# A change to a kernel

A Trainium2 kernel in Tile for eight cores. Each change is traced through the code before it is run; then its result is given, and at the end why.

## The inputs

From the reference program:

~~~python
D_MODEL = 1024
BATCH = 1
SEQ = 2048
DEPTH = 1
CHUNK = 64
POOL_WIDTH = D_MODEL // 2
POOL_WINDOWS = (2, 4, 8, 16)
N_POOL_GROUPS = len(POOL_WINDOWS)
POOL_GROUP = POOL_WIDTH // N_POOL_GROUPS
SB_WIDTH = D_MODEL - POOL_WIDTH
SB_HEAD_DIM = 64
SB_HEADS = SB_WIDTH // SB_HEAD_DIM
Q_BLOCK = 128
D_FF = 4 * D_MODEL
PLE_DIM = 256
IN_WIDTH = POOL_WIDTH + 3 * SB_WIDTH
EPS = 1e-6
kernel_name = "hybrid_pool_stickbreaking_block"
_drawn_inputs = setup_float32
def setup_float32(seed: int = 0) -> dict:
    key = jax.random.key(0)
    ks = jax.random.split(key, 20)
    f32 = jnp.float32
    def nrm(k, shape, fan_in):
        return jax.random.normal(k, shape, f32) * (fan_in ** -0.5)
    def gain(k, shape):
        return 1.0 + 0.05 * jax.random.normal(k, shape, f32)
    return {
        "x": jax.random.normal(ks[0], (BATCH, SEQ, D_MODEL), f32),
        "p": jax.random.normal(ks[1], (DEPTH, BATCH, SEQ, PLE_DIM), f32),
        "g_mix_pre": gain(ks[2], (DEPTH, D_MODEL)),
        "w_in": nrm(ks[3], (DEPTH, D_MODEL, IN_WIDTH), D_MODEL),
        "w_pool": nrm(ks[4], (DEPTH, N_POOL_GROUPS, POOL_GROUP, POOL_GROUP), POOL_GROUP),
        "pool_scale": gain(ks[5], (DEPTH, POOL_WIDTH)),
        "g_sb": gain(ks[6], (DEPTH, SB_WIDTH)),
        "w_out": nrm(ks[7], (DEPTH, D_MODEL, D_MODEL), D_MODEL),
        "g_mix_post": gain(ks[8], (DEPTH, D_MODEL)),
        "g_mlp_pre": gain(ks[9], (DEPTH, D_MODEL)),
        "w_up": nrm(ks[10], (DEPTH, D_MODEL, D_FF), D_MODEL),
        "w_down": nrm(ks[11], (DEPTH, D_FF, D_MODEL), D_FF),
        "g_mlp_post": gain(ks[12], (DEPTH, D_MODEL)),
        "w_ple_gate": nrm(ks[13], (DEPTH, D_MODEL, D_MODEL), D_MODEL),
        "w_ple_proj": nrm(ks[14], (DEPTH, PLE_DIM, D_MODEL), PLE_DIM),
        "g_ple": gain(ks[15], (DEPTH, D_MODEL)),
    }
def setup_float32(seed=0):
    import zlib
    import numpy as np
    out = dict(_drawn_inputs(seed))
    spreads = {}
    factors = {}
    for name, (base, spread) in spreads.items():
        noise = np.random.default_rng([zlib.crc32(name.encode()), seed]).standard_normal(out[name].shape)
        drawn = base * np.exp(spread * noise) if base else spread * noise
        out[name] = __import__('jax').numpy.asarray(drawn.astype(out[name].dtype))
    for name, factor in factors.items():
        out[name] = (out[name] * factor).astype(out[name].dtype)
    return out
def setup_inputs():
    return {k: jnp.asarray(v).astype(jnp.bfloat16) for k, v in setup_float32(0).items()}
~~~

## The kernel

This version passes the check below.

~~~python
import numpy as np
import ml_dtypes
import concourse.bass as bass
from concourse import mybir
BF = mybir.dt.bfloat16
F32 = mybir.dt.float32
AF = mybir.ActivationFunctionType
ALU = mybir.AluOpType
GROUPS = [list(range(8))]
EPS = 1e-6
WINDOWS = (2, 4, 8, 16)
def input_shard_spec():
    return {}
def _tables():
    stat = np.zeros((128, 256), np.float32)
    stat[:, :128] = np.eye(128)
    t = np.arange(128)
    stat[:, 128:] = np.where(t[None, :] < t[:, None], 0.0, -30000.0)
    i = np.arange(128)
    own = np.zeros((8, 128, 4, 128), np.float32)
    halo = np.zeros((8, 32, 2, 4, 128), np.float32)
    d = i[None, :] - i[:, None]
    hd = i[None, :] - (np.arange(16)[:, None] - 16)
    for r in range(8):
        for g, w in enumerate(WINDOWS):
            cnt = np.minimum(128 * r + i + 1, w)[None, :]
            own[r, :, g] = np.where((d >= 0) & (d < w), 1.0 / cnt, 0.0) - (d == 0)
            if r > 0:
                halo[r, :16, 0, g] = np.where(hd < w, 1.0 / w, 0.0)
            halo[r, 16:, 1, g] = np.where(hd < w, 1.0 / w, 0.0)
    bf = ml_dtypes.bfloat16
    return stat.astype(bf), own.reshape(8, 128, 512).astype(bf), halo.reshape(8, 32, 1024).astype(bf)
class Value:
    def __init__(self, *slots):
        self.slots, self.writers, self.users = slots, [], []
class Op:
    __slots__ = ("eng", "dur", "fn", "deps", "succ", "lat", "alloc", "vals", "rank", "level", "i", "start", "end", "inst")
class Plan:
    SYNC = 0.13
    WAIT = {"PE": 0.2, "ACT": 0.5, "DVE": 0.5, "POOL": 0.5, "DMA": 0.6}
    GREEDY = ("mm", "hn", "h2T", "tmp", "gs")
    def __init__(self, capacity, now, free):
        self.cap, self.now, self.free, self.ops, self.line = dict(capacity), now, dict(free), [], {}
        self.level = 0.0
    def op(self, eng, dur, fn, r=(), w=(), lat=0.0):
        o = Op()
        o.eng, o.dur, o.fn, o.lat, o.i, o.inst = eng, dur, fn, lat, len(self.ops), None
        o.level = self.level
        o.deps, o.alloc, o.vals, o.succ, o.rank = set(), [], [], [], None
        for v in r:
            o.deps.update(v.writers)
        for v in w:
            o.deps.update(v.writers)
            if v.slots and not v.writers:
                o.alloc.append(v)
                for s in v.slots:
                    self.line.setdefault(s, []).append(v)
        o.deps.discard(o)
        for v in set(r) | set(w):
            v.users.append(o)
            o.vals.append(v)
        for v in w:
            v.writers.append(o)
        self.ops.append(o)
        return o
    def schedule(self):
        for o in self.ops:
            for d in o.deps:
                d.succ.append(o)
        for o in reversed(self.ops):
            o.rank = o.dur + o.lat + max((u.rank + self.SYNC for u in o.succ), default=0.0)
        for o in self.ops:
            o.start = o.end = None
        used, held = {}, {}
        left = {}
        pending = {}
        for o in self.ops:
            pending.setdefault(o.eng, []).append(o)
            for v in o.vals:
                left[v] = left.get(v, 0) + 1
        prio = {o: o.rank + o.level for o in self.ops}
        for e in pending:
            pending[e].sort(key=lambda o: (-prio[o], o.i))
        free = {e: self.free.get(e, self.now) for e in pending}
        frees = []
        t, done, order = self.now, 0, []
        while done < len(self.ops):
            for f in [f for f in frees if f[0] <= t + 1e-9]:
                frees.remove(f)
                used[f[1]] -= 1
            progress = False
            for e in pending:
                if free[e] > t + 1e-9:
                    continue
                ahead = []
                for o in pending[e]:
                    if any(t0 - t < self.WAIT.get(e, 0.0) * o.dur and l >= o.level + 50 for t0, l in ahead):
                        continue
                    if any(d.end is None or d.end + d.lat + (self.SYNC if d.eng != e else 0.02) > t + 1e-9 for d in o.deps):
                        if all(d.end is not None for d in o.deps):
                            ahead.append((max(d.end + d.lat + (self.SYNC if d.eng != e else 0.02) for d in o.deps), o.level))
                        continue
                    if any(used.get(s, 0) >= self.cap.get(s, 1) or (s not in self.GREEDY and self.line[s][0] is not v) for v in o.alloc for s in v.slots):
                        continue
                    for v in o.alloc:
                        for s in v.slots:
                            used[s] = used.get(s, 0) + 1
                            self.line[s].remove(v)
                    o.start, o.end = t, t + o.dur
                    free[e] = o.end
                    pending[e].remove(o)
                    order.append(o)
                    done += 1
                    progress = True
                    for v in o.vals:
                        left[v] -= 1
                        held[v] = max(held.get(v, 0.0), o.end + o.lat)
                        if left[v] == 0:
                            for s in v.slots:
                                frees.append((held[v] + self.SYNC, s))
                    break
            if not progress:
                nxt = [f[0] for f in frees] + [x for x in free.values() if x > t + 1e-9]
                for e in pending:
                    for o in pending[e]:
                        if all(d.end is not None for d in o.deps):
                            r = max([d.end + d.lat + (self.SYNC if d.eng != e else 0.02) for d in o.deps] or [0.0])
                            if r > t + 1e-9:
                                nxt.append(r)
                nxt = [x for x in nxt if x > t + 1e-9]
                if not nxt:
                    for e in pending:
                        for o in pending[e][:6]:
                            print(e, o.i, o.fn.__qualname__.split(".")[-2:], o.fn.__code__.co_firstlineno, o.dur, [d.i for d in o.deps if d.end is None], [s for v in o.alloc for s in v.slots], [v.slots for v in o.alloc], [self.line[s][0] is v for v in o.alloc for s in v.slots])
                    print(used)
                assert nxt, "no step can run"
                t = min(nxt)
        return order
def kernel(tc, ins, outs):
    nc = tc.nc
    x, p, out = ins["x"], ins["p"], outs[0]
    stat_np, own_np, halo_np = _tables()
    stat_d = nc.inline_tensor(stat_np, name="stat_tab")
    own_d = nc.inline_tensor(own_np, name="own_tab")
    halo_d = nc.inline_tensor(halo_np, name="halo_tab")
    pid = nc.sync.partition_id()
    from contextlib import ExitStack
    with ExitStack() as st:
        cst = st.enter_context(tc.sbuf_pool(name="cst", bufs=1))
        wk = st.enter_context(tc.sbuf_pool(name="wk", bufs=1))
        big = st.enter_context(tc.sbuf_pool(name="big", bufs=1))
        ps = st.enter_context(tc.psum_pool(name="ps", bufs=1))
        SLOT = 8192
        def place(slot, shape, dt, name, byte=0, bufs=1):
            return big.tile(shape, dt, name=name, tag=name, bufs=bufs, offset=slot * SLOT + byte)
        def psum(shape, dt, tag):
            bufs = {"z": 2, "tr": 1, "o": 1, "acc0": 1, "acc1": 1, "mm": 2}[tag]
            return ps.tile(shape, dt, name=tag, tag=tag, bufs=bufs)
        SY = mybir.DependencyInfo(mybir.DependencyClass.Sync, mybir.DependencyReason.DATA)
        def behind(load, inst):
            tc.add_manual_dep(load.ins, inst.ins.name, SY, reason="keeps the DMA queues short for an exchange")
        mh = cst.tile([128, 8], F32, name="mh")
        zero = cst.tile([128, 1], F32, name="zero")
        nc.gpsimd.memset(zero[:], 0.0)
        nc.gpsimd.memset(mh[:], -0.5)
        warm = cst.tile([128, 1], F32, name="warm")
        nc.scalar.activation(warm[:], zero[:], AF.Sigmoid)
        xt = [cst.tile([128, 1024], BF, name=f"x{T}") for T in range(2)]
        xh = place(4, [32, 1024], BF, "xh", 6144)
        for T in range(2):
            nc.sync.dma_start(out=xt[T][:], in_=x[0, bass.ds(pid * 128 + 1024 * T, 128), :])
        stat = cst.tile([128, 256], BF, name="stat")
        nc.scalar.dma_start(out=stat[:], in_=stat_d[:, :])
        ident = stat[:, 0:128]
        dmask = stat[:, 128:256]
        grow = cst.tile([24, 128], BF, name="grow")
        nc.scalar.dma_start(out=grow[0:8, :], in_=ins["g_mix_pre"][0].rearrange("(k p) -> k p", p=128))
        nc.scalar.dma_start(out=grow[8:16, :], in_=ins["g_mlp_pre"][0].rearrange("(k p) -> k p", p=128))
        nc.scalar.dma_start(out=grow[16:20, :], in_=ins["g_sb"][0].rearrange("(k p) -> k p", p=128))
        nc.scalar.dma_start(out=grow[20:24, :], in_=ins["pool_scale"][0].rearrange("(k p) -> k p", p=128))
        w_in = ins["w_in"][0].rearrange("(k p) n -> p k n", p=128)
        w_up = ins["w_up"][0].rearrange("(k p) n -> p k n", p=128)
        w_dn = ins["w_down"][0].rearrange("(f j p) n -> f p j n", p=128, j=4)
        w_gt = ins["w_ple_gate"][0].rearrange("(k p) n -> p k n", p=128)
        win = []
        def load_win(lo, slot):
            w = place(slot, [128, 8, 512], BF, f"win{slot}")
            nc.sync.dma_start(out=w[:], in_=w_in[:, :, lo:lo + 512])
            win.append(w)
        load_win(512, 0)
        load_win(1024, 1)
        nc.sync.dma_start(out=xh[0:16, :], in_=x[0, bass.ds((pid * 128 + 2032) % 2048, 16), :])
        nc.sync.dma_start(out=xh[16:32, :], in_=x[0, bass.ds(pid * 128 + 1008, 16), :])
        load_win(1536, 2)
        load_win(0, 3)
        Mo = [place(7, [128, 512], BF, f"Mo{T}", 3072 + 1024 * T) for T in range(2)]
        Mh = place(7, [32, 2, 512], BF, "Mh", 5120)
        wpool = cst.tile([128, 4, 128], BF, name="wpool")
        pt = [None, None]
        gbc = {}
        for n in ("g_mix_post", "g_mlp_post"):
            gbc[n] = cst.tile([128, 1024], BF, name=n)
        wout = place(8, [128, 8, 1024], BF, "wout")
        w_ot = ins["w_out"][0].rearrange("(k p) n -> p k n", p=128)
        rqk = [cst.tile([128, 8, 2, 128], BF, name=f"rqk{T}") for T in range(2)]
        rv = [cst.tile([128, 8, 64], BF, name=f"rv{T}") for T in range(2)]
        ro = [cst.tile([128, 8, 64], BF, name=f"ro{T}") for T in range(2)]
        def rsq(ms, w=1, scale2=None):
            rs = wk.tile([128, 8], F32, name="rs", tag="rs", bufs=6)[0:ms.shape[0], 0:w]
            nc.gpsimd.tensor_scalar(out=rs, in0=ms, scalar1=EPS, scalar2=None, op0=ALU.add)
            nc.gpsimd.tensor_tensor(out=rs, in0=rs, in1=mh[0:ms.shape[0], 0:w], op=ALU.pow)
            return rs
        def square(src, n, scale, ms):
            junk = wk.tile([128, 1024], BF, name="junk", tag="junk", bufs=1)
            nc.scalar.activation(junk[0:src.shape[0], 0:n], src, AF.Square, scale=scale, accum_out=ms)
        def msq():
            return wk.tile([128, 2], F32, name="ms", tag="ms", bufs=6)
        hnT = place(4, [128, 8, 288], BF, "hnT")
        hh = place(7, [128, 8, 32], BF, "hh", 7168)
        mqk = [place(5, [64, 8, 2, 128], BF, f"mqk{T}", 4096 * T) for T in range(2)]
        mv = [place(6, [128, 8, 64], BF, f"mv{T}", 6144 + 1024 * T) for T in range(2)]
        gT = cst.tile([128, 24], F32, name="gT")
        def norm(src, P):
            ms = msq()
            square(src, 1024, 1.0 / 32, ms[0:P, 0:1])
            rs = rsq(ms[0:P, 0:1])
            hn = wk.tile([128, 1024], BF, name="hn", tag="hn", bufs=2)
            nc.vector.tensor_scalar(out=hn[0:P, :], in0=src, scalar1=rs, scalar2=None, op0=ALU.mult)
            return hn
        def norm_T(hn, P, dst, tag="tr"):
            tp = psum([128, 8, 128], BF, tag)
            for k in range(8):
                nc.tensor.transpose(tp[:, k, 0:P], hn[0:P, k * 128:(k + 1) * 128], ident[0:P, 0:P])
            for (lo, n, d) in dst:
                nc.vector.tensor_tensor(out=d, in0=tp[:, :, lo:lo + n], in1=gT[:, 0:8].unsqueeze(2).to_broadcast([128, 8, n]), op=ALU.mult)
            return tp
        colA = (16, 160)
        dd = {}
        def qk(T, c, half=None):
            c0 = colA[T]
            if half != 1:
                dd["qk", T, c] = psum([128, 4, 128], F32, "mm")
            q4 = dd["qk", T, c]
            for h in range(4) if half is None else (2 * half, 2 * half + 1):
                for k in range(8):
                    nc.tensor.matmul(q4[:, h, :], lhsT=win[c][:, k, h * 128:(h + 1) * 128], rhs=hnT[:, k, c0:c0 + 128], start=(k == 0), stop=(k == 7))
        def qk_evac(T, c):
            q4 = dd["qk", T, c]
            mv_ = mqk[T][:, :, c, :].rearrange("p (j g) t -> p g j t", g=2)
            nc.vector.tensor_copy(mv_[:, 0], q4[0:64])
            nc.scalar.copy(mv_[:, 1], q4[64:128])
        def vproj(T, half=None):
            c0 = colA[T]
            if half != 1:
                dd["v", T] = psum([128, 512], F32, "mm")
            v = dd["v", T]
            for k in range(8) if half is None else range(4 * half, 4 * half + 4):
                nc.tensor.matmul(v[:], lhsT=hnT[:, k, c0:c0 + 128], rhs=win[2][:, k, :], start=(k == 0), stop=(k == 7))
        def v_evac(T):
            v = dd["v", T]
            nc.vector.tensor_copy(mv[T][:], v[:].rearrange("p (h c) -> p h c", h=8))
        om = [cst.tile([128, 8, 64], BF, name=f"om{T}") for T in range(2)]
        def send_qk(cc, T, sem):
            i1 = cc.remote_dma_broadcast_einops(rqk[T][0:64].rearrange("p s c t -> p s (c t)"), mqk[T][:].rearrange("p s c t -> p s (c t)"), remote_sem=sem, rearrange="R p S f -> S p R f")
            cc.wait_inc(sem, i1, acquire=[rqk[T][:]])
        def send_v(cc, T, sem):
            i2 = cc.remote_dma_broadcast_einops(rv[T][:], mv[T][:], remote_sem=sem, rearrange="R p S f -> S p R f")
            cc.wait_inc(sem, i2, acquire=[rv[T][:]])
        def send_o(cc, T, sem):
            i2 = cc.remote_dma_broadcast_einops(ro[T][:], om[T][:], remote_sem=sem, rearrange="R p S f -> S p R f")
            cc.wait_inc(sem, i2, acquire=[ro[T][:]])
        E_ = mybir.EngineType
        st.enter_context(tc.manual_schedule(engines={E_.PE, E_.Activation, E_.DVE, E_.Pool, E_.SP}))
        H = (slice(0, 512), slice(512, 1024))
        ypT = cst.tile([128, 4, 256], BF, name="ypT")
        us = [place(7, [128, 512], BF, f"us{T}", 1024 * T) for T in range(2)] + [place(7, [32, 512], BF, "ush", 2048)]
        e = [cst.tile([128, 1024], BF, name=f"e{T}") for T in range(2)]
        ht = [cst.tile([128, 1024], F32, name=f"h{T}") for T in range(2)]
        srs = [cst.tile([128, 1], F32, name=f"srs{T}") for T in range(2)]
        ob = [[cst.tile([128, 512], BF, name=f"ob0{n}") for n in range(2)], [place(12 + n, [128, 512], BF, f"ob1{n}") for n in range(2)]]
        hnA = norm(xt[0][:], 128)
        hnB = norm(xt[1][:], 128)
        for T in range(2):
            nc.gpsimd.memset(rqk[T][64:128, :, :, :], 0.0)
        gp = psum([128, 24], BF, "tr")
        nc.tensor.transpose(gp[:], grow[:], ident[0:24, 0:24])
        nc.vector.tensor_copy(gT[:], gp[:])
        norm_T(hnA, 128, [(0, 128, hnT[:, :, 16:144])])
        cms = {}
        cms["m1"] = tc.collective(replica_groups=GROUPS, sems=4, shared_outs=[rqk[0][:], rqk[1][:], rv[0][:], rv[1][:]])
        cc1 = cms["c1"] = cms["m1"].__enter__()
        qk(0, 0)
        qk_evac(0, 0)
        norm_T(hnB, 128, [(0, 128, hnT[:, :, 160:288])])
        qk(0, 1)
        qk_evac(0, 1)
        send_qk(cc1, 0, cc1.sems[0])
        vproj(0)
        v_evac(0)
        send_v(cc1, 0, cc1.sems[1])
        cap = {"z": 2, "tr": 1, "o": 1, "acc0": 1, "acc1": 1, "mm": 2, "R": 4, "a": 4, "aT": 2, "os": 2, "hn": 2, "h2T": 2, "relu": 2, "mT": 3, "tmp": 2, "gs": 2}
        pl = Plan(cap, 26.3, {"DMA": 28.5, "POOL": 28.3})
        op, V = pl.op, Value
        PE, ACT, DVE, POOL, DMA = "PE", "ACT", "DVE", "POOL", "DMA"
        MM = 1.0 / 1950
        def ready(t, *slots):
            v = V(*slots)
            o = op("X%d" % len(pl.ops), 0.0, lambda: None, w=[v])
            o.lat = max(0.0, t - pl.now)
            return v
        class Box:
            pass
        QK, RV = [ready(28.9), None], [ready(30.5), None]
        WIN = [ready(20.0, "s0"), ready(21.0, "s1"), ready(23.8, "s2"), ready(27.0, "s3")]
        HNT, XH, MQK, MV = ready(20.0, "s4"), ready(21.0), V("s5"), V()
        S6, S7 = ready(0.0, "s6"), ready(0.0, "s7")
        def dma(nbytes_us, fn, r=(), w=()):
            return op(DMA, nbytes_us, fn, r=r, w=w, lat=1.6)
        def start(out_, in_):
            return nc.sync.dma_start(out=out_, in_=in_)
        MO, WP, GM, GL, WO = V(), V(), V(), V(), [V("s8"), V("s9")]
        def ld_m():
            start(Mo[0][:], own_d[bass.ds(pid, 1), :, :].rearrange("o p c -> (o p) c"))
            start(Mo[1][:], own_d[1, :, :])
            return start(Mh[:].rearrange("p a b -> p (a b)"), halo_d[bass.ds(pid, 1), :, :].rearrange("o p c -> (o p) c"))
        dma(1.0, ld_m, r=[S7], w=[MO])
        dma(0.75, lambda: start(wpool[:], ins["w_pool"][0].rearrange("g c d -> c g d")), w=[WP])
        dma(0.8, lambda: start(gbc["g_mix_post"][:], ins["g_mix_post"][0, :].partition_broadcast(128)), w=[GM])
        dma(0.8, lambda: start(gbc["g_mlp_post"][:], ins["g_mlp_post"][0, :].partition_broadcast(128)), w=[GL])
        for h in range(4):
            dma(1.6, lambda h=h: start(wout[:, 2 * h:2 * h + 2, :], w_ot[:, 2 * h:2 * h + 2, :]), w=[WO[h // 2]])
        def sq(src, n, scale, ms, r, w):
            return op(ACT, 0.1 + 0.09 + n / 1200 + 0.05, lambda: square(src(), n, scale, ms()), r=r, w=w)
        pl.level = 900.0
        def proj_b(c):
            q4 = V("mm")
            for h in range(2):
                op(PE, 2048 * MM, lambda h=h: qk(1, c, h), r=[WIN[c], HNT], w=[q4])
            def ev0():
                v = mqk[1][:, :, c, :].rearrange("p (j g) t -> p g j t", g=2)
                return nc.vector.tensor_copy(v[:, 0], dd["qk", 1, c][0:64])
            def ev1():
                v = mqk[1][:, :, c, :].rearrange("p (j g) t -> p g j t", g=2)
                return nc.scalar.copy(v[:, 1], dd["qk", 1, c][64:128])
            x0, x1 = V(), V()
            op(DVE, 0.6, ev0, r=[q4, MQK], w=[x0])
            op(ACT, 0.48, ev1, r=[q4, MQK], w=[x1])
            return [x0, x1]
        op("X", 0.0, lambda: None, w=[MQK])
        xs = proj_b(0) + proj_b(1)
        def exchange(cost, fn, r, w):
            t = V()
            op(POOL, 1.0, fn, r=r, w=[t], lat=0.2)
            for v in r:
                pass
            return op(DMA, cost, lambda: None, r=[t], w=w, lat=1.3)
        QK[1], RV[1] = V(), V()
        tq, tv = V(), V()
        exchange(0.75, lambda: send_qk(cc1, 1, cc1.sems[2]), xs + [MQK], [QK[1]])
        vp = V("mm")
        for h in range(2):
            op(PE, 2048 * MM, lambda h=h: vproj(1, h), r=[WIN[2], HNT], w=[vp])
        op(DVE, 0.6, lambda: v_evac(1), r=[vp, S6], w=[MV])
        exchange(0.4, lambda: send_v(cc1, 1, cc1.sems[3]), [MV, QK[1], S6], [RV[1]])
        pl.level = 800.0
        HS, HR, HN, HP, HH = V(), V(), V("hn"), V("mm"), V()
        bh = Box()
        def h1():
            bh.ms = msq()
            square(xh[:], 1024, 1.0 / 32, bh.ms[0:32, 0:1])
        def h2():
            bh.rs = rsq(bh.ms[0:32, 0:1])
        def h3():
            bh.hn = wk.tile([128, 1024], BF, name="hn", tag="hn", bufs=2)
            return nc.vector.tensor_scalar(out=bh.hn[0:32, :], in0=xh[:], scalar1=bh.rs, scalar2=None, op0=ALU.mult)
        def h4():
            bh.tp = norm_T(bh.hn, 32, [], "mm")
        def h5():
            return nc.vector.tensor_tensor(out=hh[:], in0=bh.tp[:, :, 0:32], in1=gT[:, 0:8].unsqueeze(2).to_broadcast([128, 8, 32]), op=ALU.mult)
        op(ACT, 1.05, h1, r=[XH, HNT], w=[HS])
        op(POOL, 0.8, h2, r=[HS], w=[HR])
        op(DVE, 0.4, h3, r=[HR, XH, HNT], w=[HN])
        op(PE, 0.25, h4, r=[HN], w=[HP])
        op(DVE, 0.35, h5, r=[HP, S7], w=[HH])
        US = [V() for _ in range(3)]
        def u_proj(b, h):
            lo, n = ((16, 128), (160, 128), (0, 32))[b]
            if h == 0:
                dd["ups", b] = psum([128, 512], F32, "mm")
            u = dd["ups", b]
            for k in range(4 * h, 4 * h + 4):
                l = hnT[:, k, lo:lo + n] if b < 2 else hh[:, k, :]
                nc.tensor.matmul(u[0:n, :], lhsT=l, rhs=win[3][:, k, :], start=(k == 0), stop=(k == 7))
            dd["u", b] = u[0:n, :]
        for b in range(3):
            up_ = V("mm")
            for h in range(2):
                op(PE, 2048 * MM, lambda b=b, h=h: u_proj(b, h), r=[WIN[3], HNT, HH, S7] if b == 2 else [WIN[3], HNT], w=[up_])
            op(ACT, 0.48, lambda b=b: nc.scalar.copy(us[b][:], dd["u", b]), r=[up_, S7], w=[US[b]])
        YP = [V(), V()]
        def pool_win(T):
            d = psum([128, 4, 128], F32, "mm")
            for g in range(4):
                cs = slice(g * 128, (g + 1) * 128)
                nc.tensor.matmul(d[:, g, :], lhsT=us[T][:, cs], rhs=Mo[T][:, cs], start=True, stop=False)
                nc.tensor.matmul(d[:, g, :], lhsT=us[2][:, cs], rhs=Mh[:, T, cs], start=False, stop=True)
            dd["d", T] = d
        def pool_evac(T):
            dd[T] = wk.tile([128, 4, 128], BF, name="dpool", tag="dpool", bufs=2)
            return nc.vector.tensor_copy(dd[T][:], dd["d", T][:])
        def pool_mm(T):
            y = psum([128, 4, 128], F32, "mm")
            for g in range(4):
                nc.tensor.matmul(y[:, g, :], lhsT=wpool[:, g, :], rhs=dd[T][:, g, :], start=True, stop=True)
            dd["y", T] = y
        def y_evac(T):
            return nc.vector.tensor_tensor(out=ypT[:, :, T * 128:(T + 1) * 128], in0=dd["y", T][:], in1=gT[:, 20:24].unsqueeze(2).to_broadcast([128, 4, 128]), op=ALU.mult)
        for T in range(2):
            a_, b_, c_ = V("mm"), V(), V("mm")
            op(PE, 1.6, lambda T=T: pool_win(T), r=[US[T], US[2], MO, S7], w=[a_])
            op(DVE, 0.6, lambda T=T: pool_evac(T), r=[a_], w=[b_])
            op(PE, 0.3, lambda T=T: pool_mm(T), r=[b_, WP], w=[c_])
            op(DVE, 0.6, lambda T=T: y_evac(T), r=[c_], w=[YP[T]])
        osm, mso = {}, [cst.tile([128, 8], F32, name=f"mso{T}") for T in range(2)]
        ends = ({4: 8, 0: 4}, {4: 8, 0: 4})
        OM, RO = [[], []], [V(), V()]
        FIRST = {}
        def attention(T):
            ob_, OV = Box(), None
            for r in reversed(range(8)):
                prev = None
                for Tk, nb in [(T, r + 1)] + ([(0, 8)] if T else []):
                    prev = piece(T, r, Tk, nb, prev, T == 0 or Tk == 0)
                q = prev
                if r in ends[T]:
                    batch(T, r, ends[T][r], q)
        ocur = {}
        def piece(T, r, Tk, nb, prev, last):
            b, n = Box(), nb * 128
            b.prev, b.T, b.r = prev, T, r
            b.tag = "acc0" if T == 0 and r % 2 == 0 else "tr"
            b.Rv, b.av, b.tv, b.aTv = V("R"), V("a"), V(b.tag), V("aT")
            def tile_R():
                b.R = wk.tile([128, 1025], F32, name="R", tag="R", bufs=4)
            def one():
                tile_R()
                return nc.gpsimd.memset(b.R[:, n:n + 1], 1.0)
            if prev is None:
                op(POOL, 0.05, one, w=[b.Rv])
            sigs = []
            for ci, c0 in enumerate(reversed(range(0, nb, 4))):
                c1 = min(c0 + 4, nb)
                w = (c1 - c0) * 128
                has = prev is None and c1 == nb
                zv = V("z")
                bz = Box()
                def zf(c0=c0, c1=c1, w=w, has=has, bz=bz):
                    bz.z = psum([128, 512], F32, "z")
                    nc.tensor.matmul(bz.z[:, 0:w], lhsT=rqk[T][:, r, 0, :], rhs=rqk[Tk][:, c0:c1, 1, :], start=True, stop=not has)
                    if has:
                        nc.tensor.matmul(bz.z[:, w - 128:w], lhsT=ident, rhs=dmask, start=False, stop=True)
                def sf(c0=c0, w=w, bz=bz, ci=ci):
                    if ci == 0 and prev is not None:
                        tile_R()
                    return nc.scalar.activation(b.R[:, c0 * 128:c0 * 128 + w], bz.z[:, 0:w], AF.Sigmoid, scale=-0.125)
                op(PE, (w + 128 * has) * MM + 0.05, zf, r=[QK[T], QK[Tk]], w=[zv])
                op(ACT, 0.06 + w / 1200, sf, r=[zv], w=[b.Rv])
            def scan():
                if prev is not None:
                    nc.vector.tensor_copy(b.R[:, n:n + 1], prev.R[:, 0:1])
                v = b.R[:, 0:n][:, ::-1]
                return nc.vector.tensor_tensor_scan(out=v, data0=v, data1=zero[:].to_broadcast([128, n]), initial=1.0 if prev is None else b.R[:, n:n + 1], op0=ALU.mult, op1=ALU.add)
            op(DVE, 0.06 + n / 480 + (0.13 if prev is not None else 0), scan, r=[b.Rv] + ([prev.Rv] if prev is not None else []), w=[b.Rv])
            def sub():
                b.a = wk.tile([128, 1024], BF, name="a", tag="a", bufs=4)
                return nc.gpsimd.tensor_tensor(out=b.a[:, 0:n], in0=b.R[:, 1:n + 1], in1=b.R[:, 0:n], op=ALU.subtract)
            op(POOL, 0.14 + n * 2.1 / 1000, sub, r=[b.Rv], w=[b.av])
            def tr():
                b.tp = psum([128, 8, 128], BF, b.tag)
                for j in range(nb):
                    nc.tensor.transpose(b.tp[:, j, :], b.a[:, j * 128:(j + 1) * 128], ident)
            def cp():
                b.aT = wk.tile([128, 8, 128], BF, name="aT", tag="aT", bufs=2)
                return nc.scalar.copy(b.aT[:, 0:nb, :], b.tp[:, 0:nb, :])
            op(PE, nb * 128 * MM + 0.06, tr, r=[b.av], w=[b.tv])
            op(ACT, 0.06 + n / 1200, cp, r=[b.tv], w=[b.aTv])
            if prev is None and (r == 7 or r + 1 in ends[T]):
                ocur["v"], ocur["b"] = V("o"), Box()
                ocur["b"].new = True
            ov, ob_ = ocur["v"], ocur["b"]
            lo = max(x for x in ends[T] if x <= r)
            b.ov, b.ob = ov, ob_
            def av():
                if ob_.new:
                    ob_.o, ob_.new = psum([128, 4, 64], F32, "o"), False
                for j in range(nb):
                    nc.tensor.matmul(ob_.o[:, r - lo, :], lhsT=b.aT[:, j, :], rhs=rv[Tk][:, j, :], start=prev is None and j == 0, stop=last and j == nb - 1)
            op(PE, nb * 64 * MM + 0.03, av, r=[b.aTv, RV[Tk]], w=[ov])
            return b
        def batch(T, lo, hi, q):
            os_, b, s_, m_, r_ = V("os"), Box(), V(), V(), V()
            om_ = V()
            def n1():
                b.os = wk.tile([128, 4, 64], F32, name="os", tag="os", bufs=2)
                return nc.vector.tensor_copy(b.os[:, 0:hi - lo, :], q.ob.o[:, 0:hi - lo, :])
            def n2():
                for r in range(lo, hi):
                    square(b.os[:, r - lo, :], 64, 0.125, mso[T][:, r:r + 1])
            def n3():
                b.rs = rsq(mso[T][:, lo:hi], hi - lo)
            def n4():
                return nc.vector.tensor_tensor(out=om[T][:, lo:hi, :], in0=b.os[:, 0:hi - lo, :], in1=b.rs.unsqueeze(2).to_broadcast([128, hi - lo, 64]), op=ALU.mult)
            op(DVE, 0.34, n1, r=[q.ov], w=[os_])
            op(ACT, 0.27 * (hi - lo), n2, r=[os_], w=[m_])
            op(POOL, 0.3 + 0.28 + 0.19 * (hi - lo), n3, r=[m_], w=[r_])
            op(DVE, 0.36, n4, r=[r_, os_], w=[om_])
            OM[T].append(om_)
        pl.level = 1000.0
        attention(0)
        E2 = V()
        def open_e2():
            cms["m1"].__exit__(None, None, None)
            cms["m2"] = tc.collective(replica_groups=GROUPS, sems=2, shared_outs=[ro[0][:], ro[1][:]])
            cms["c2"] = cms["m2"].__enter__()
        op(POOL, 0.4, open_e2, r=[RV[1], QK[1]], w=[E2])
        exchange(0.4, lambda: send_o(cms["c2"], 0, cms["c2"].sems[0]), OM[0] + [E2], [RO[0]])
        pl.level = 700.0
        attention(1)
        def last_o():
            send_o(cms["c2"], 1, cms["c2"].sems[1])
            cms["m2"].__exit__(None, None, None)
        exchange(0.4, last_o, OM[1] + [E2, RO[0]], [RO[1]])
        pl.level = 0.0
        EE = [V(), V()]
        def ple(T):
            b = Box()
            tp_, pT_, pe_, ms_, rs_ = V("z"), V(), [V("z"), V("z")], V(), V()
            def f1():
                b.tp = psum([128, 2, 128], BF, "z")
                for k in range(2):
                    nc.tensor.transpose(b.tp[:, k, :], pt[T][:, k * 128:(k + 1) * 128], ident)
            def f2():
                b.pT = place(2, [128, 2, 128], BF, f"pT{T}", 7168 + 512 * T)
                return nc.vector.tensor_copy(b.pT[:], b.tp[:])
            def f3(n):
                if n == 0:
                    b.ms = msq()
                    b.pe = [None, None]
                b.pe[n] = psum([128, 512], F32, "z")
                for k in range(2):
                    nc.tensor.matmul(b.pe[n][:], lhsT=b.pT[:, k, :], rhs=dd["wple"][:, k, H[n]], start=(k == 0), stop=(k == 1))
            def f4(n):
                square(b.pe[n][:], 512, 1.0 / 32, b.ms[:, n:n + 1])
            def f5():
                nc.gpsimd.tensor_tensor(out=b.ms[:, 0:1], in0=b.ms[:, 0:1], in1=b.ms[:, 1:2], op=ALU.add)
                b.rs = rsq(b.ms[:, 0:1])
            def f6(n):
                return nc.vector.scalar_tensor_tensor(out=e[T][:, H[n]], in0=b.pe[n][:], scalar=b.rs, in1=gbc["g_ple"][:, H[n]], op0=ALU.mult, op1=ALU.mult)
            op(PE, 0.2, f1, r=[PL], w=[tp_])
            op(DVE, 0.22, f2, r=[tp_, PL], w=[pT_])
            for n in range(2):
                op(PE, 0.55, lambda n=n: f3(n), r=[pT_, PL], w=[pe_[n]])
                op(ACT, 0.6, lambda n=n: f4(n), r=[pe_[n]], w=[ms_])
            op(POOL, 1.0, f5, r=[ms_], w=[rs_])
            for n in range(2):
                op(DVE, 0.68, lambda n=n: f6(n), r=[rs_, pe_[n], PL], w=[EE[T]])
        def resid(T, accf, accv, msf, msv, gname, gv, base, basev, s=None, sv=()):
            c = Box()
            m_, r_, h_, hb_ = V(), V(), [V(), V()], V("hn")
            tm = [V("tmp"), V("tmp")]
            def r1():
                ms = msf()
                c.m1 = wk.tile([128, 1], F32, name="m1", tag="m1", bufs=4)
                i = nc.vector.tensor_scalar(out=c.m1[:], in0=ms[:, 1:2], scalar1=ms[:, 0:1], scalar2=1.0, op0=ALU.add, op1=ALU.mult)
                if s is not None:
                    i = nc.vector.tensor_scalar(out=c.m1[:], in0=c.m1[:], scalar1=s, scalar2=s, op0=ALU.mult, op1=ALU.mult)
                return i
            def r2():
                c.rs = rsq(c.m1[:])
            def r2b():
                c.rs2 = wk.tile([128, 1], F32, name="m1", tag="m1", bufs=4)
                i = nc.vector.tensor_mul(c.rs2[:], c.rs, s)
                c.rs = c.rs2[:]
                return i
            def r3(n):
                if n == 0:
                    c.tmp = [None, None]
                c.tmp[n] = wk.tile([128, 512], F32, name="tmp", tag="tmp", bufs=2)
                return nc.vector.scalar_tensor_tensor(out=c.tmp[n][:], in0=accf(n)[:], scalar=c.rs, in1=gbc[gname][:, H[n]], op0=ALU.mult, op1=ALU.mult)
            def r4(n):
                return nc.vector.tensor_add(ht[T][:, H[n]], c.tmp[n][:], base[:, H[n]])
            def r5(n):
                if n == 0:
                    c.hb = wk.tile([128, 1024], BF, name="hn", tag="hn", bufs=2)
                return nc.scalar.copy(c.hb[:, H[n]], ht[T][:, H[n]])
            op(DVE, 0.15 if s is None else 0.35, r1, r=[msv, *sv], w=[m_])
            op(POOL, 0.8, r2, r=[m_], w=[r_])
            if s is not None:
                op(DVE, 0.1, r2b, r=[r_, *sv], w=[r_])
            for n in range(2):
                op(DVE, 0.68, lambda n=n: r3(n), r=[r_, accv[n], gv], w=[tm[n]])
                op(DVE, 0.62, lambda n=n: r4(n), r=[tm[n], *basev], w=[h_[n]])
                op(ACT, 0.54, lambda n=n: r5(n), r=[h_[n]], w=[hb_])
            return c, h_, hb_
        def tpose(T, c, hb_, gcol):
            b, hT_ = Box(), V("h2T")
            tv_ = [V("mm"), V("mm")]
            def t1(n):
                if n == 0:
                    b.tp = [None, None]
                b.tp[n] = psum([128, 8, 128], BF, "mm")
                for k in range(4):
                    nc.tensor.transpose(b.tp[n][:, k, :], c.hb[:, (4 * n + k) * 128:(4 * n + k + 1) * 128], ident)
            def t2(n):
                if n == 0:
                    b.hT = wk.tile([128, 8, 128], BF, name="h2T", tag="h2T", bufs=2)
                ks = slice(4 * n, 4 * n + 4)
                if gcol is None:
                    if n == 0:
                        return nc.scalar.copy(b.hT[:, ks, :], b.tp[n][:, 0:4, :])
                    return nc.vector.tensor_copy(b.hT[:, ks, :], b.tp[n][:, 0:4, :])
                return nc.vector.tensor_tensor(out=b.hT[:, ks, :], in0=b.tp[n][:, 0:4, :], in1=gT[:, gcol + 4 * n:gcol + 4 * n + 4].unsqueeze(2).to_broadcast([128, 4, 128]), op=ALU.mult)
            for n in range(2):
                op(PE, 0.33, lambda n=n: t1(n), r=[hb_], w=[tv_[n]])
                if gcol is None and n == 0:
                    op(ACT, 0.5, lambda n=n: t2(n), r=[tv_[n]], w=[hT_])
                else:
                    op(DVE, 0.62, lambda n=n: t2(n), r=[tv_[n]], w=[hT_])
            return b, hT_
        def mix(T):
            b = Box()
            tp_, ys_, ms_ = V("mm"), V(), V()
            accv = [V("acc0"), V("acc1")] if T == 0 else [V("z"), V("z")]
            def f1():
                b.tp = psum([128, 4, 128], BF, "mm")
                rof = ro[T][:].rearrange("p h c -> p (h c)")
                for k in range(4):
                    nc.tensor.transpose(b.tp[:, k, :], rof[:, k * 128:(k + 1) * 128], ident)
            def f2():
                b.ysT = wk.tile([128, 4, 128], BF, name="ysT", tag="ysT")
                return nc.vector.tensor_tensor(out=b.ysT[:], in0=b.tp[:], in1=gT[:, 16:20].unsqueeze(2).to_broadcast([128, 4, 128]), op=ALU.mult)
            def f3(n, h):
                if n == 0 and h == 0:
                    b.acc, b.ms = [None, None], msq()
                if h == 0:
                    b.acc[n] = psum([128, 512], F32, (f"acc{n}", "z")[T])
                for k in range(4 * h, 4 * h + 4):
                    l = ypT[:, k, T * 128:(T + 1) * 128] if k < 4 else b.ysT[:, k - 4, :]
                    nc.tensor.matmul(b.acc[n][:], lhsT=l, rhs=wout[:, k, H[n]], start=(k == 0), stop=(k == 7))
            def f4(n):
                square(b.acc[n][:], 512, 1.0 / 32, b.ms[:, n:n + 1])
            op(PE, 0.33, f1, r=[RO[T]], w=[tp_])
            op(DVE, 0.62, f2, r=[tp_], w=[ys_])
            for n in range(2):
                for h in range(2):
                    op(PE, 2048 * MM, lambda n=n, h=h: f3(n, h), r=[YP[T], WO[h], ys_, RO[T]], w=[accv[n]])
                op(ACT, 0.6, lambda n=n: f4(n), r=[accv[n]], w=[ms_])
            c, h_, hb_ = resid(T, lambda n: b.acc[n], accv, lambda: b.ms, ms_, "g_mix_post", GM, xt[T], [])
            sm, sv = V(), V()
            def f5():
                b.ms2 = msq()
                square(ht[T][:], 1024, 1.0 / 32, b.ms2[:, 0:1])
            def f6():
                nc.gpsimd.tensor_scalar(out=srs[T][:], in0=b.ms2[:, 0:1], scalar1=EPS, scalar2=None, op0=ALU.add)
                nc.gpsimd.tensor_tensor(out=srs[T][:], in0=srs[T][:], in1=mh[:, 1:2], op=ALU.pow)
            op(ACT, 1.05, f5, r=h_, w=[sm])
            op(POOL, 0.8, f6, r=[sm], w=[sv])
            t, tv = tpose(T, c, hb_, 8)
            return t, tv, h_, sv
        WT = {}
        def load_up(fc, slot, *more):
            v = V(*((f"s{slot}",) + more))
            def f(h):
                if h == 0:
                    WT["u", v] = place(slot, [128, 8, 512], BF, f"u{fc}_{slot}")
                return start(WT["u", v][:, 4 * h:4 * h + 4, :], w_up[:, 4 * h:4 * h + 4, fc * 512:(fc + 1) * 512])
            for h in range(2):
                dma(1.6, lambda h=h: f(h), w=[v])
            return v
        def load_dn(fc, slot):
            v = V(f"s{slot}")
            def f(h):
                if h == 0:
                    WT["d", v] = place(slot, [128, 4, 1024], BF, f"d{fc}_{slot}")
                return start(WT["d", v][:, 2 * h:2 * h + 2, :], w_dn[fc][:, 2 * h:2 * h + 2, :])
            for h in range(2):
                dma(1.6, lambda h=h: f(h), w=[v])
            return v
        turn = []
        def mlp(T, order, weights, t, tv, h_, sv):
            b, accv, ms_ = Box(), [V("acc0"), V("acc1")], V()
            n_ = len(order)
            state = []
            def up(i):
                q, mv_, rl, mt = Box(), V("mm"), V("relu"), V("mT")
                wu = weights[order[i]][0]
                def f(half):
                    if half == 0:
                        q.m = psum([128, 4, 128], F32, "mm")
                    w = WT["u", wu]
                    for j in (0, 1) if half == 0 else (2, 3):
                        for k in range(8):
                            nc.tensor.matmul(q.m[:, j, :], lhsT=w[:, k, j * 128:(j + 1) * 128], rhs=t.hT[:, k, :], start=(k == 0), stop=(k == 7))
                def g():
                    q.r = wk.tile([128, 4, 128], BF, name="relu", tag="relu", bufs=2)
                    return nc.scalar.activation(q.r[:], q.m[:], AF.Relu)
                def g2():
                    q.mT = wk.tile([128, 4, 128], BF, name="mT", tag="mT", bufs=3)
                    return nc.vector.tensor_mul(q.mT[:], q.r[:], q.r[:])
                for half in range(2):
                    op(PE, 2048 * MM, lambda half=half: f(half), r=[tv, wu] + turn, w=[mv_])
                turn[:] = [mv_]
                op(ACT, 0.5, g, r=[mv_], w=[rl])
                op(DVE, 0.36, g2, r=[rl], w=[mt])
                return q, mt
            def down(i, q, mt):
                wd = weights[order[i]][1]
                lastf = i == n_ - 1
                def f(half):
                    if i == 0 and half == 0:
                        b.acc, b.ms = [psum([128, 512], F32, f"acc{n}") for n in range(2)], msq()
                    w = WT["d", wd]
                    pairs = [(j, half) for j in range(4)] if lastf else [(j, n) for j in (2 * half, 2 * half + 1) for n in range(2)]
                    for j, n in pairs:
                        nc.tensor.matmul(b.acc[n][:], lhsT=q.mT[:, j, :], rhs=w[:, j, H[n]], start=(i == 0 and j == 0), stop=(lastf and j == 3))
                for half in range(2):
                    op(PE, 2048 * MM, lambda half=half: f(half), r=[mt, wd], w=[accv[half]] if lastf else accv)
                    if lastf:
                        op(ACT, 0.6, lambda half=half: square(b.acc[half][:], 512, 1.0 / 32, b.ms[:, half:half + 1]), r=[accv[half]], w=[ms_])
            ups = [up(0)]
            for i in range(n_):
                if i + 1 < n_:
                    ups.append(up(i + 1))
                down(i, *ups[i])
            return resid(T, lambda n: b.acc[n], accv, lambda: b.ms, ms_, "g_mlp_post", GL, ht[T], h_, s=srs[T][:], sv=[sv])
        def gate(T, wg, c, hb_, h_, after):
            t, tv = tpose(T, c, hb_, None)
            def half(n):
                b, gv, gs_, ov = Box(), V("mm"), V("gs"), V()
                def f1():
                    b.g = psum([128, 512], F32, "mm")
                    w = WT["u", wg[n]]
                    for k in range(8):
                        nc.tensor.matmul(b.g[:], lhsT=t.hT[:, k, :], rhs=w[:, k, :], start=(k == 0), stop=(k == 7))
                def f2():
                    b.gs = wk.tile([128, 512], BF, name="gs", tag="gs", bufs=2)
                    return nc.scalar.activation(b.gs[:], b.g[:], AF.Sigmoid)
                def f3():
                    nc.vector.tensor_mul(b.gs[:], b.gs[:], e[T][:, H[n]])
                    return nc.vector.tensor_add(ob[T][n][:], b.gs[:], ht[T][:, H[n]])
                op(PE, 4096 * MM, f1, r=[tv, wg[n]], w=[gv])
                op(ACT, 0.5, f2, r=[gv], w=[gs_])
                op(DVE, 1.0, f3, r=[gs_, EE[T], h_[n]], w=[ov])
                after(n, ov)
            half(0)
            half(1)
        WA = {}
        for fc, (su, sd) in enumerate(((10, 11), (12, 13), (0, 1), (2, 3), (4, 5), (6, 7), (10, 11), (12, 13))):
            WA[fc] = (load_up(fc, su), load_dn(fc, sd))
        pl.level = 1000.0
        tA = mix(0)
        pl.level = 0.0
        cA, hA, hbA = mlp(0, list(range(8)), WA, *tA)
        pl.level = 700.0
        tB = mix(1)
        pl.level = 0.0
        wg = []
        for n in range(2):
            v = V(f"s{n}")
            def f(n=n, v=v):
                WT["u", v] = place(n, [128, 8, 512], BF, f"gt{n}")
                return start(WT["u", v][:], w_gt[:, :, n * 512:(n + 1) * 512])
            dma(3.18, f, w=[v])
            wg.append(v)
        WB = dict(WA)
        WB[0] = (load_up(0, 8), load_dn(0, 9))
        WB[1] = (load_up(1, 12), load_dn(1, 13))
        WB[2] = (load_up(2, 10), load_dn(2, 11))
        cB, hB, hbB = mlp(1, [7, 6, 5, 4, 3, 0, 1, 2], WB, *tB)
        PL = V("s2")
        def ld_ple():
            for T in range(2):
                pt[T] = place(2, [128, 256], BF, f"pt{T}", 6144 + 512 * T)
                start(pt[T][:], p[0, 0, bass.ds(pid * 128 + 1024 * T, 128), :])
            dd["wple"] = place(2, [128, 2, 1024], BF, "wple")
            start(dd["wple"][:], ins["w_ple_proj"][0].rearrange("(k p) n -> p k n", p=128))
            gbc["g_ple"] = place(2, [128, 1024], BF, "gple", 4096)
            return start(gbc["g_ple"][:], ins["g_ple"][0, :].partition_broadcast(128))
        dma(2.8, ld_ple, w=[PL])
        ple(0)
        ple(1)
        gat = [[None, None], [None, None]]
        GV = [[V("s4"), V("s5")], [V("s6"), V("s7")]]
        E3 = V()
        def open_e3():
            for T in range(2):
                for n in range(2):
                    gat[T][n] = place(4 + 2 * T + n, [128, 8, 512], BF, f"gat{T}{n}")
            cms["m3"] = tc.collective(replica_groups=GROUPS, sems=4, shared_outs=[gat[T][n][:] for T in range(2) for n in range(2)])
            cms["c3"] = cms["m3"].__enter__()
        op(POOL, 0.4, open_e3, r=[RO[1]], w=[E3] + GV[0] + GV[1])
        done = []
        def send_out(T, n, ov):
            def f():
                cc = cms["c3"]
                sem = cc.sems[2 * T + n]
                i2 = cc.remote_dma_broadcast_einops(gat[T][n][:], ob[T][n][:], remote_sem=sem, repeat="R p f -> S p R f")
                cc.wait_inc(sem, i2, acquire=[gat[T][n][:]])
            v = V()
            exchange(2.91, f, [ov, E3], [v])
            dma(3.15, lambda: start(out[0, T * 1024:(T + 1) * 1024, H[n]].rearrange("(r p) c -> p r c", p=128), gat[T][n][:]), r=[v, GV[T][n]], w=[V()])
        pl.level = -500.0
        gate(0, wg, cA, hbA, hA, lambda n, ov: send_out(0, n, ov))
        pl.level = 0.0
        gate(1, wg, cB, hbB, hB, lambda n, ov: send_out(1, n, ov))
        order = pl.schedule()
        order.sort(key=lambda o: (o.start, o.i))
        gates = []
        for o in order:
            i = o.fn()
            o.inst = i
            if o.eng == DMA and i is not None:
                g = [x for x in gates if x.end <= o.start - 2.0]
                if g:
                    behind(i, max(g, key=lambda x: x.end).inst)
            elif i is not None and o.eng in (ACT, DVE):
                gates.append(o)
        cms["m3"].__exit__(None, None, None)
~~~

## The check

Each version is built for the chip and then run in the instruction-level simulator with its race detector on. The run must end, and the outputs must be finite and agree with the reference within bounds. A version can fail by a data race, a semaphore race, a deadlock, NaN or inf, wrong values, a read of memory that it has not written, or a refusal by the build. The simulator fills memory that was never written with NaN and refuses most reads of bytes that still belong to an earlier tile. Tile gives a tile its slot at its first write; tiles of one tag take their slots in the order in which the code first writes them, while other ready work may be reordered; a deadlock over slots is found when the kernel is built.

## Change 1, to the kernel above

~~~diff
--- before.py
+++ after.py
@@ -2,6 +2,7 @@
 import ml_dtypes
 import concourse.bass as bass
 from concourse import mybir
+from concourse.libnrt import PhysicalAddress, get_dma_mask_from_physical, logical_to_physical_core_id
 BF = mybir.dt.bfloat16
 F32 = mybir.dt.float32
 AF = mybir.ActivationFunctionType
@@ -804,10 +805,16 @@
             def f():
                 cc = cms["c3"]
                 sem = cc.sems[2 * T + n]
-                i2 = cc.remote_dma_broadcast_einops(gat[T][n][:], ob[T][n][:], remote_sem=sem, repeat="R p f -> S p R f")
-                cc.wait_inc(sem, i2, acquire=[gat[T][n][:]])
+                for arm in tc.SwitchCoreId([mybir.EngineType.Pool], n=128):
+                    me = arm.logical % 8
+                    phys = [logical_to_physical_core_id(arm.logical - me + r, node_id_4=arm.node_id_4, trn_type="TRN2") for r in range(8)]
+                    masks = [get_dma_mask_from_physical(q, phys[0]) for q in phys]
+                    pa = PhysicalAddress.from_phys(phys[0], node_id=arm.node_id_4)
+                    cc.remote_dma(gat[T][n][:, me, :], ob[T][n][:], remote_sem=sem, pid=pa.pnc, routing_id=pa.rid, dma_engine_mask=masks[me])
+                    if me == 0:
+                        cc.wait_inc(sem, sum(m.bit_count() for m in masks), acquire=[gat[T][n][:]])
             v = V()
-            exchange(2.91, f, [ov, E3], [v])
+            exchange(0.7, f, [ov, E3], [v])
             dma(3.15, lambda: start(out[0, T * 1024:(T + 1) * 1024, H[n]].rearrange("(r p) c -> p r c", p=128), gat[T][n][:]), r=[v, GV[T][n]], w=[V()])
         pl.level = -500.0
         gate(0, wg, cA, hbA, hA, lambda n, ov: send_out(0, n, ov))
~~~

### Trace

1. The diff by hunks.
 - Import hunk: adds `PhysicalAddress`, `get_dma_mask_from_physical`, `logical_to_physical_core_id`. It touches no memory.
 - `send_out`, the body of `f`: the broadcast of `ob[T][n]` becomes a `tc.SwitchCoreId` on Pool with one `cc.remote_dma` per arm. It touches `gat[T][n]` (slots 4 to 7), `ob[T][n]` and `cc.sems[2 * T + n]`. `wait_inc` is now under `if me == 0`.
 - `exchange(2.91, ...)` becomes `exchange(0.7, ...)`: a planned duration, with no buffer.

2. Names and arithmetic of the arms. `n=128` gives arms with logical ids 0 to 127, and `me = arm.logical % 8`. For logical 0, `me` is 0 and `phys` lists cores 0 to 7. For logical 5, `me` is 5 and `arm.logical - me + r` again runs 0 to 7. For logical 127, `me` is 7 and the range is 120 to 127. So `phys[0]` is the first core of the group in every arm, and `masks[me]` is the mask for the route from this core to `phys[0]`. `GROUPS` has eight members, so the group size matches. No index leaves `phys` or `masks`.

3. Shapes. `gat[T][n]` is `[128, 8, 512]` BF, so `gat[T][n][:, me, :]` is `[128, 512]`, and `ob[T][n][:]` is `[128, 512]`. Both are SBUF, 1024 bytes per partition. The destination at `me` starts at byte `1024 * me` inside the 8192-byte slot; for `me = 7` it ends at byte 8192. Eight senders fill disjoint blocks. The operands are legal for a DMA, which may reach SBUF but not PSUM, and no transpose is asked for.

4. Do the increments on the root meet its wait? Each sender r targets only the root, with mask `masks[r]`. The root waits for `sum(m.bit_count() for m in masks)`. If an instruction adds one per engine in its mask, eight senders give exactly that sum, computed from the same list in the sender's arm and in the root's arm. The definition of `remote_dma` is not printed, so its increment per engine cannot be checked further. Each (T, n) has its own semaphore: 2·0+0, 1, 2, 3 of `sems=4`. No increments of two halves mix, so one half's completion cannot meet another half's wait. The Trainium skill, on DMA bandwidth and descriptors, says that only the full count means all data has landed; the wait asks for the full sum. The root closes here.

5. Can the root's `gat` be overwritten early? `gat` lies in slots 4 to 7, which held `WA[4]` and `WA[5]` weights. `open_e3` takes `w=[E3] + GV[0] + GV[1]` and the collective lists all four tiles in `shared_outs`, as before. Each send has `r=[t]` through `[ov, E3]`. The handshake stays within the collective, whose code is not printed. The new sends reach a subset of the old destinations, so no new address is written. No fault is shown here.

6. The source side. `ob[T][n]` is written once, by `f3` in `gate`, and `send_out` has `ov` in its reads, so the write precedes the send in the plan; nothing rewrites `ob` later. The early end of the wait on cores 1 to 7 exposes no reuse of `ob`. This closes.

7. What do cores 1 to 7 receive in `gat`? For `me = 5`, the arm runs `cc.remote_dma(gat[T][n][:, me, :], ob[T][n][:], ..., pid=pa.pnc, ...)` with `pa` built from `phys[0]`. The bytes land in core 0's SBUF. No arm of any core names `phys[1]` to `phys[7]` as a destination. Before the change, `repeat="R p f -> S p R f"` delivered every sender's block to every receiver. Now core 5's own `gat[0][0]` gets no bytes, and neither do its other three.

8. Who reads `gat` on those cores? The line after the exchange is unchanged:
 `dma(3.15, lambda: start(out[0, T * 1024:(T + 1) * 1024, H[n]].rearrange("(r p) c -> p r c", p=128), gat[T][n][:]), ...)`.
 It stands outside the `SwitchCoreId` and outside `if me == 0`. `start` is `nc.sync.dma_start`, with no core condition. All eight cores run it four times, over all eight blocks of `gat[T][n]`.

9. Does any other line write those bytes as `gat` on cores 1 to 7? `place(4 + 2 * T + n, ...)` only makes the tile; no memset and no local copy of `ob` into `gat` is printed. `shared_outs` declares a destination and carries no data in the printed lines. The bytes at slot 4 on core 5 last belonged to `u4_4`, loaded by `load_up(4, 4)`; slot 5 to `d4_5`; slots 6 and 7 to `u5_6` and `d5_7`. The store thus reads 8192 bytes per partition of an earlier tile's weights. Nor does a wait protect it: `wait_inc` with its `acquire` is in the root's arm alone, but even a wait could not supply bytes that nobody sends.

10. Would the read be harmless if only core 0's `out` were compared? The rule of the check refuses most reads of bytes of an earlier tile whatever happens to the output, and core 5 executes such a read. If the simulator let the bytes through, core 5's `out` would hold finite weights, which would be wrong values if that copy is compared. The refusal comes before any comparison.

11. Planned cost. `0.7` in place of `2.91` lets the plan place the store 2.21 µs earlier in its list. The `r=[v, GV[T][n]]` dependence still puts the store after the send in code order, and on the root the semaphore wait holds it. No deadlock follows from the number: slots 4 to 7 have no later user after `gat`. This place closes.

12. Weighing. The root's gather is consistent in shape, address and count. The certain fault on every schedule is the unconditional store on cores 1 to 7, which reads four `gat` tiles that no core writes there. A hang from the unprinted handshake or a builder complaint about the arms is only possible. Wrong values would come second, after the read. The forecast is a refused read of another tile's bytes; a pass is open only if the collective's claim of `gat` counts as a write and only the root's output is compared.

Verdict before the run: it reads memory that it has not written, or goes out of bounds (chance of passing: 27 in 100).

### Result

The version read memory that it had not written, or went out of bounds.

~~~text
concourse.bass_interp.WorkerFailure: Worker process crashed during simulation: 4 (exit code 1), 5 (exit code 1), 6 (exit code 1), 8 (exit code 1)
Worker 4 raised RuntimeError: Attempt to read data for sbuf tensor gat00_2043 (id: 258) accessed memory that's potentially conflicting with
- u4_4_687 (line 156, id: 109)
(The other workers' errors are in this exception's `raised`, and on stderr.)
~~~

## Trying a fix

Steps 7 to 9 found this fault: worker 4 reads gat00_2043 in the unconditional store while the bytes of slot 4 still belong to u4_4_687. The repair must keep the gather to one root, so only the root may run the store, for all four halves.

~~~diff
--- before.py
+++ after.py
@@ -816,5 +816,9 @@
             v = V()
             exchange(0.7, f, [ov, E3], [v])
-            dma(3.15, lambda: start(out[0, T * 1024:(T + 1) * 1024, H[n]].rearrange("(r p) c -> p r c", p=128), gat[T][n][:]), r=[v, GV[T][n]], w=[V()])
+            def store():
+                for arm in tc.SwitchCoreId([mybir.EngineType.SP], n=128):
+                    if arm.logical % 8 == 0:
+                        start(out[0, T * 1024:(T + 1) * 1024, H[n]].rearrange("(r p) c -> p r c", p=128), gat[T][n][:])
+            dma(3.15, store, r=[v, GV[T][n]], w=[V()])
         pl.level = -500.0
         gate(0, wg, cA, hbA, hA, lambda n, ov: send_out(0, n, ov))
~~~

The SP arms put the read of gat only where me is 0, after the join of the Pool arms, so the root's store waits for the summed count and the other cores never touch the unfilled tiles. The store returns None, so it gets no manual dependence across an arm. The main risk is that the outputs of cores 1 to 7, now unwritten, are compared too; empty SP arms are a smaller one. Chance of passing: 60 in 100.

The patched version passed the check.

The run confirms that the check accepts the store on the root only, with the gather kept; the patched version was not run on a chip. The patch cures the fault. Cores 1 to 7 no longer fill `out`, and as `store` returns `None`, the four stores lose the order that `behind` could give them. Sending each block to every core again would also fill `gat`, but would undo the change.

## Why change 1 failed

The deciding rule is the check's: most reads of bytes that still belong to an earlier tile are refused, and the store's read of `gat[T][n]` is among them. Before the change, `repeat="R p f -> S p R f"` protected the store, since it filled all eight blocks of `gat[T][n]` on every core that ran it.

On a chip the other cores would store old weight bytes into their `out`. Whether that spoils the result depends on whose `out` is used, or whether it is shared, which the printed code does not settle.

The trace in hindsight. Steps 7 to 9 decided it, and the message confirms the pair of tiles that step 9 gives for slot 4.

Step 4 is loose: "the wait asks for the full sum" holds, but the call only declares the count; the later read of `gat` waits, not an engine. Step 9 calls `wait_inc` a wait in the same way.

False, step 9: the ground given for "Nor does a wait protect it", that the count is in the root's arm alone. The join pads the other arms to the root's total, so the store on those cores waits for that total too. The finding stands, since padding brings no bytes. Step 6 speaks of "the early end of the wait on cores 1 to 7": that wait is for the padded total. Its finding on `ob` stands, since nothing rewrites `ob`.

Step 4's increment per mask bit rested on unprinted code; the patched version keeps it and passed. Step 5 misplaces `r=[t]`: in `exchange` the send is the POOL step, which reads `[ov, E3]` and writes `t`, and `r=[t]` belongs to the empty DMA step planned after it; the order it argues from is unaffected.

To carry over. When an exchange that filled a buffer on every core is narrowed to one receiver, check that each later read of that buffer runs only on the receiver, or on a core that fills the buffer in another way first; a count announced or padded elsewhere supplies no data.
